# A change to a kernel

A Trainium2 kernel in Tile. Each change is traced through the code before it is run; then its result is given, and at the end why.

## The inputs

From the reference program:

~~~python
D_MODEL = 2048
BATCH = 1
SEQ = 256
DEPTH = 1
S5_WIDTH = D_MODEL // 2
S5_GROUP = 16
S5_GROUPS = S5_WIDTH // S5_GROUP
S5_STATE = 64
S5_DT_MIN = 0.001
S5_DT_MAX = 0.1
DN_HEADS = 8
DN_DK = 128
DN_DV = 128
DN_QK_WIDTH = DN_HEADS * DN_DK
DN_V_WIDTH = DN_HEADS * DN_DV
DN_CONV = 4
DN_CHUNK = 64
DN_DT_MIN = 0.001
DN_DT_MAX = 0.1
FFN_DIM = 5632
FFN_CONV = 3
NORM_EPS = 1e-6
OFF_U = S5_WIDTH
OFF_QKV = OFF_U + 2 * DN_QK_WIDTH + DN_V_WIDTH
OFF_Z = OFF_QKV + DN_V_WIDTH
OFF_BETA = OFF_Z + DN_HEADS
OFF_ALPHA = OFF_BETA + DN_HEADS
OFF_GS = OFF_ALPHA + D_MODEL
N_IN = OFF_GS + D_MODEL
SPLITS = [OFF_U, OFF_QKV, OFF_Z, OFF_BETA, OFF_ALPHA, OFF_GS]
D_MIX = D_MODEL
D_POOL = D_MIX // 2
POOL_WINDOWS = (2, 4, 8, 16)
N_POOL_GROUPS = len(POOL_WINDOWS)
POOL_GROUP_DIM = D_POOL // N_POOL_GROUPS
D_GLA = D_MIX - D_POOL
GLA_HEADS = 4
GLA_DV = D_GLA // GLA_HEADS
GLA_DK_TOTAL = D_GLA // 2
GLA_DK = GLA_DK_TOTAL // GLA_HEADS
GLA_GATE_RANK = 16
CHUNK = 64
D_FF = 5632
def setup_inputs(seed=0):
    out = dict(first_inputs(seed))
    for name, value in second_inputs(seed + 1).items():
        if name != "x":
            out[name + "_2"] = value
    return out
def setup_inputs(seed=0):
    import zlib
    import numpy as np
    out = dict(_drawn_inputs(seed))
    spreads = {}
    factors = {'mix_norm_w': 3.553,
     's5_log_dt': 32.184,
     's5_a_re': 64.0,
     's5_a_im': 32.008,
     's5_b_re': 44.0,
     's5_b_im': 46.04,
     's5_c_re': 44.688,
     's5_c_im': 45.016,
     'dn_norm_w': 7.213,
     'ffn_norm_w': 3.218,
     'ffn1_norm_2': 3.116,
     'b_alpha_2': 8.0,
     'gla_norm_2': 22.491,
     'ffn2_norm_2': 8.0,
     'final_norm_2': 8.491,
     'pool_scale_2': 3.169}
    for name, (base, spread) in spreads.items():
        noise = np.random.default_rng([zlib.crc32(name.encode()), seed]).standard_normal(out[name].shape)
        drawn = base * np.exp(spread * noise) if base else spread * noise
        out[name] = __import__('jax').numpy.asarray(drawn.astype(out[name].dtype))
    for name, factor in factors.items():
        out[name] = (out[name] * factor).astype(out[name].dtype)
    return out
~~~

## The kernel

This version passes the check below. Parts that the changes do not touch are left out, as marked.

~~~python
import math
from contextlib import ExitStack
import numpy as np
import concourse.bass as bass
import concourse.tile as tile
from concourse import mybir
from concourse._compat import with_exitstack
F32 = mybir.dt.float32
F32R = mybir.dt.float32r
I32 = mybir.dt.int32
AF = mybir.ActivationFunctionType
ALU = mybir.AluOpType
PSUM = bass.MemoryType.PSUM
P = 128
T = 256
D = 2048
KT = D // P
EPS = 1e-6
HEADS = 8
FT = 44
NS = 32
PC = {}
# ... lines 23 to 31 left out
NPC = _n
CC = {}
# ... lines 34 to 37 left out
NCC = _n
NC1 = P
@with_exitstack
def tile_kernel(ctx: ExitStack, tc: tile.TileContext, A, out, cfg=None):
# ... lines 42 to 45 left out
    const = ctx.enter_context(tc.tile_pool(name="const", bufs=1))
    wp = ctx.enter_context(tc.tile_pool(name="wp", bufs=3))
    hp = ctx.enter_context(tc.tile_pool(name="hp", bufs=2))
    xp = ctx.enter_context(tc.tile_pool(name="xp", bufs=1))
    ev = ctx.enter_context(tc.tile_pool(name="ev", bufs=2))
    pg = ctx.enter_context(tc.tile_pool(name="pg", bufs=4, space=PSUM))
    px = ctx.enter_context(tc.tile_pool(name="px", bufs=4, space=PSUM))
    def bank():
        return px.tile([P, 512], F32, tag="side", name="side")
    def v3(ap, b):
        return ap.rearrange("p (a b) -> p a b", b=b)
    prm = const.tile([P, NPC], F32, name="prm")
    def quarter(q, name, keep=None):
        t = xp.tile([P, 4, T], F32, tag=f"x{q}", name=f"{name}{q}")
        if keep is not None:
            keep.append(t)
        return [t[:, i, :] for i in range(4)]
    def load_w(src, n=1024):
        raw = wp.tile([P, n], F32, tag="wr", bufs=cfg.get("wr", 4), name="wr")
        sp.dma_start(out=raw, in_=src)
        return raw
    x0, xq0 = [], []
    for q in range(4):
        t = xp.tile([P, 4, T], F32, tag=f"x{q}", name=f"x{q}")
# ... lines 70 to 75 left out
    def par(name, i=0, n=1):
        o, _ = PC[name]
        return prm[:, o + i : o + i + n]
    ones_mean = const.tile([P, P], F32, name="ones_mean")
    pool_e.memset(ones_mean, 1.0 / D)
    ones = const.tile([P, P], F32, name="ones")
    pool_e.memset(ones, 1.0)
    epst = const.tile([P, 2], F32, name="epst")
    pool_e.memset(epst[:, 0:1], EPS)
    pool_e.memset(epst[:, 1:2], EPS * EPS * P)
    warm = const.tile([P, 2], F32, name="warm")
    def warm_sqrt():
        act.activation(warm, epst, AF.Sqrt)
    warm_sqrt()
    ident = const.tile([P, P], F32, name="ident")
    sp.dma_start(out=ident, in_=A["ident"])
    def split_w(src, n=1024):
        raw = load_w(src, n)
        hi = wp.tile([P, n], F32R, tag="wh", bufs=cfg.get("wh", 3), name="wh")
        lo = wp.tile([P, n], F32R, tag="wl", bufs=cfg.get("wl", 3), name="wl")
        with tc.high_priority(offset=cfg.get("hpo", 600)):
            act.copy(out=hi, in_=raw)
            dve.tensor_tensor(out=lo, in0=raw, in1=hi.bitcast(F32), op=ALU.subtract)
        return hi, lo
    def split_x(dst, src):
        act.copy(out=dst[:, 0, :], in_=src)
        dve.tensor_tensor(out=dst[:, 1, :], in0=src, in1=dst[:, 0, :].bitcast(F32), op=ALU.subtract)
    def mm3(ps, wh, wl, xt, first, last):
        pe.matmul(ps, wl, xt[:, 0, :], start=first, stop=False)
        pe.matmul(ps, wh, xt[:, 1, :], start=False, stop=False)
        pe.matmul(ps, wh, xt[:, 0, :], start=False, stop=last)
    def gemm(srcs, xts):
        ps = pg.tile([P, T], F32, tag="pt", name="pt")
        n = len(xts)
        k = 0
        for s in srcs:
            hi, lo = split_w(s)
            h3, l3 = v3(hi, P), v3(lo, P)
            for j in range(8):
                mm3(ps, h3[:, j, :], l3[:, j, :], xts[k], k == 0, k == n - 1)
                k += 1
        return ps
    def gemm2(srcs, xts):
        ps = pg.tile([P, 2, T], F32, tag="pt", name="pt2")
# ... lines 120 to 130 left out
    def low_half(ps, scale=1.0):
        t = ev.tile([P, T], F32, tag="e0", bufs=3, name="lowh")
        act.activation(t, ps[:, 1, :], AF.Copy, scale=scale)
        return t
    def join(o, ps):
        add(o, ps[:, 0, :], low_half(ps))
    def gemm_f32(raws, xs):
        ps = pg.tile([P, T], F32, tag="pt", name="pt")
        for i, raw in enumerate(raws):
            r3 = v3(raw, P)
            for j in range(8):
                k = 8 * i + j
                pe.matmul(ps, r3[:, j, :], xs[k], start=k == 0, stop=k == len(xs) - 1)
        return ps
    def rsqrt(r, s, t):
        act.activation(r, s, AF.Sqrt)
        dve.reciprocal(out=r, in_=r)
        mul(t, s, r)
        mul(t, t, r)
        ts(t, t, -0.5, ALU.mult, 1.5, ALU.add)
        mul(r, r, t)
    def rstd_of(acc, pre=None, ps=None):
# ... lines 153 to 155 left out
        r = ev.tile([P, T], F32, tag="rstd", bufs=2, name="rstd")
        a = ev.tile([P, T], F32, tag="e0", bufs=3, name="ra")
        b = ev.tile([P, T], F32, tag="e1", bufs=3, name="rb")
# ... lines 159 to 166 left out
    def square(k, xk, acc):
        if k == 0:
            act.activation(acc, xk, AF.Square)
        else:
            sq = ev.tile([P, T], F32, tag="sq", name="sq")
            act.activation(sq, xk, AF.Square)
            dve.tensor_tensor(out=acc, in0=acc, in1=sq, op=ALU.add)
    def rstd_tok(acc, pre=None, sb=True):
# ... lines 175 to 177 left out
        c = ev2.tile([P, 4, 2], F32, tag="rc", bufs=2, name="rc")
# ... lines 179 to 189 left out
        rd = ev2.tile([P, 2, P], F32, tag="rdg", bufs=1, name="rdg")
# ... lines 191 to 196 left out
        b = ev.tile([P, T], F32, tag="rstd", bufs=2, name="rstd")
# ... lines 198 to 200 left out
        def __init__(self):
            self.acc = None
        def add(self, k, xk):
            if k == 0:
                self.acc = new_acc()
            square(k, xk, self.acc)
            if k == KT - 2:
                act.activation(warm, self.acc[:, 0:2], AF.Sqrt)
        def rstd(self):
            return rstd_tok(self.acc)[0]
    def norm_block(k, xk, gain):
        g = par(gain, k)
        h = hp.tile([P, 2, T], F32R, tag=f"h{k}", name=f"h{k}")
        act.activation(h[:, 0, :], xk, AF.Copy, scale=g)
        dve.scalar_tensor_tensor(out=h[:, 1, :], in0=xk, scalar=g, in1=h[:, 0, :].bitcast(F32),
                                 op0=ALU.mult, op1=ALU.subtract)
        return h
    def new_acc():
        return ev2.tile([P, T], F32, tag="acc", bufs=2, name="acc")
    def scratch(i, shape, name):
        return hp.tile(shape, F32, tag=f"h{8 + i}", name=name)
    lanes = [[], []]
    side = lanes[0]
    credit = [0.0]
    def pump(n):
        credit[0] += n
        while credit[0] >= 1.0:
            credit[0] -= 1.0
            for lane in lanes:
                while lane:
                    try:
                        next(lane[0])
                        break
                    except StopIteration:
                        lane.pop(0)
    def drain():
        while any(lanes):
            pump(1)
    def mul(o, a, b):
        dve.tensor_tensor(out=o, in0=a, in1=b, op=ALU.mult)
    def add(o, a, b):
        dve.tensor_tensor(out=o, in0=a, in1=b, op=ALU.add)
    def sub(o, a, b):
        dve.tensor_tensor(out=o, in0=a, in1=b, op=ALU.subtract)
    def ts(o, a, s1, op0, s2=None, op1=None):
        if op1 is None:
            dve.tensor_scalar(out=o, in0=a, scalar1=s1, scalar2=None, op0=op0)
        else:
            dve.tensor_scalar(out=o, in0=a, scalar1=s1, scalar2=s2, op0=op0, op1=op1)
    def stt(o, a, s, b, op0, op1):
        dve.scalar_tensor_tensor(out=o, in0=a, scalar=s, in1=b, op0=op0, op1=op1)
    MAGIC = 12582912.0
    def exp_acc(o, src, tmp):
        xx, kk, r, p = tmp(), tmp(), tmp(), tmp()
        ts(xx, src, 89.0, ALU.min, -104.0, ALU.max)
        ts(kk, xx, 1.4426950408889634, ALU.mult, MAGIC, ALU.add)
        ts(kk, kk, -MAGIC, ALU.add)
        stt(r, kk, -0.693359375, xx, ALU.mult, ALU.add)
        stt(r, kk, 2.12194440e-4, r, ALU.mult, ALU.add)
        ts(p, r, 1.0 / 5040.0, ALU.mult)
# ... lines 261 to 264 left out
        ts(r, r, -MAGIC, ALU.add)
        sub(kk, kk, r)
        i1 = tmp(I32)
        ts(i1, r, 127.0, ALU.add, 8388608.0, ALU.mult)
# ... lines 269 to 272 left out
    def log1p_exp_negabs(o, src, tmp):
        e, z, z2 = o, tmp(), tmp()
        act.activation(e, src, AF.Abs)
        act.activation(e, e, AF.Exp, scale=-1.0)
        ts(z, e, 2.0, ALU.add)
        dve.reciprocal(out=z, in_=z)
        mul(z, z, e)
        mul(z2, z, z)
        ts(o, z2, 2.0 / 17.0, ALU.mult)
        for k in range(7, 0, -1):
            stt(o, o, 2.0 / (2 * k + 1), z2, ALU.add, ALU.mult)
        stt(o, o, 2.0, z, ALU.add, ALU.mult)
    def wsrc(name, b, n=2):
        return [A[name][n * b + i] for i in range(n)]
    mctx = ExitStack()
    mp = mctx.enter_context(tc.tile_pool(name="mp", bufs=1))
    xg = [scratch(i, [P, 2, T], "xg") for i in range(8)]
    xg = [t[:, i, :] for t in xg for i in range(2)]
    ps = bank()
    for q in range(4):
        sq = [hp.tile([P, 2, T], F32, tag=f"h{2 * q + i}", name="sq0") for i in range(2)]
        for k in range(4 * q, 4 * q + 4):
            act.activation(xg[k], x0[k], AF.Copy, scale=par("mix_norm", k))
        act.activation(sq[0], xq0[q][:, 0:2, :], AF.Square)
        mul(sq[1], xq0[q][:, 2:4, :], xq0[q][:, 2:4, :])
        add(sq[1], sq[1], sq[0])
        add(sq[0][:, 0, :], sq[1][:, 0, :], sq[1][:, 1, :])
        pe.matmul(ps[:, :T], ones_mean, sq[0][:, 0, :], start=q == 0, stop=q == 3)
    u = mp.tile([P, 8, T], F32, tag="g0", name="u")
    nu = cfg.get("nu", 4)
    first = [gemm_f32(raw0 if b == 0 else [load_w(s) for s in wsrc("w_u", b)], xg) for b in range(nu)]
    r0 = rstd_of(None, ps=ps)
    for b in range(nu):
        mul(u[:, b, :], first[b], r0)
    hs = []
    for k in range(KT):
        h = hp.tile([P, 2, T], F32R, tag=f"h{k}", name=f"h{k}")
        stt(x0[k], x0[k], par("mix_norm", k), r0, ALU.mult, ALU.mult)
        split_x(h, x0[k])
        hs.append(h)
    def gemm_u():
        for b in range(nu, 8):
            ps = gemm(wsrc("w_u", b), hs)
            act.copy(out=u[:, b, :], in_=ps)
    ys = [None] * 8
    def put_ys(kt):
        y = hp.tile([P, 2, T], F32R, tag=f"h{kt if kt < 4 else kt + 4}", name=f"ys{kt}")
        split_x(y, u[:, kt, :])
        ys[kt] = y
    cst = mctx.enter_context(tc.tile_pool(name="cst", bufs=1))
    cs_t = [cst.tile([P, NC1], F32, name="cs_t")]
    sp.dma_start(out=cs_t[0], in_=A["cst"][:, :NC1])
    def con(name, i=0, n=P):
        o = CC[name][0] + i * P
        return cs_t[0][:, o : o + n] if o < NC1 else cs_t[1][:, o - NC1 : o - NC1 + n]
    ea = cst.tile([P, 8], F32, name="ea")
    s5ctx = ExitStack()
    sp_ = s5ctx.enter_context(tc.tile_pool(name="s5", bufs=2))
    def s5():
        cw = 40
        cnt = [0]
        pts = [scratch(i, [P, 512], "s5p") for i in range(4)]
        def tmp(dt=F32, w=NS):
            i = cnt[0]
            cnt[0] += 1
            t = pts[i // 12][:, cw * (i % 12) : cw * (i % 12) + w]
            return t if dt is F32 else t.bitcast(dt)
        lr, li = par("s5_re", 0, NS), par("s5_im", 0, NS)
        dts = tmp(w=40)
        ldt = tmp(w=40)
        dve.tensor_copy(out=ldt[:, :NS], in_=par("log_dt", 0, NS))
        dve.tensor_copy(out=ldt[:, NS:], in_=par("a_log", 0, 8))
        exp_acc(dts, ldt, lambda dt=F32: tmp(dt, 40))
        dve.tensor_copy(out=ea, in_=dts[:, NS:])
        dt = dts[:, :NS]
        mag = cst.tile([P, NS], F32, name="mag")
        z = tmp()
        mul(z, lr, dt)
        exp_acc(mag, z, tmp)
        yield
        th, n, r, q2, odd, r2, s, c = (tmp() for _ in range(8))
        mul(th, li, dt)
        ts(n, th, 2.0 / math.pi, ALU.mult, MAGIC, ALU.add)
        ts(n, n, -MAGIC, ALU.add)
        c1 = 1.5703125
        c2 = float(np.float32(np.round((math.pi / 2 - c1) * 2.0**22) / 2.0**22))
        c3 = math.pi / 2 - c1 - c2
        stt(r, n, -c1, th, ALU.mult, ALU.add)
        stt(r, n, -c2, r, ALU.mult, ALU.add)
        stt(r, n, -c3, r, ALU.mult, ALU.add)
        ts(q2, n, 0.25, ALU.mult, -0.375, ALU.add)
        ts(q2, q2, MAGIC, ALU.add)
        ts(q2, q2, -MAGIC, ALU.add)
        stt(n, q2, -4.0, n, ALU.mult, ALU.add)
        ts(q2, n, 1.5, ALU.is_ge)
        stt(odd, q2, -2.0, n, ALU.mult, ALU.add)
        mul(r2, r, r)
        ts(s, r2, 1.0 / 362880.0, ALU.mult)
        for k in (-1.0 / 5040.0, 1.0 / 120.0, -1.0 / 6.0):
            stt(s, s, k, r2, ALU.add, ALU.mult)
        stt(s, s, 1.0, r, ALU.add, ALU.mult)
        ts(c, r2, -1.0 / 3628800.0, ALU.mult)
        for k in (1.0 / 40320.0, -1.0 / 720.0, 1.0 / 24.0, -0.5):
            stt(c, c, k, r2, ALU.add, ALU.mult)
        ts(c, c, 1.0, ALU.add)
        ev_, so, co = tmp(), tmp(), tmp()
        ts(ev_, odd, -1.0, ALU.mult, 1.0, ALU.add)
        t1, t2 = tmp(), tmp()
        mul(t1, s, ev_)
        mul(t2, c, odd)
        add(so, t1, t2)
        mul(t1, c, ev_)
        mul(t2, s, odd)
        add(co, t1, t2)
        ts(q2, q2, -2.0, ALU.mult, 1.0, ALU.add)
        mul(so, so, q2)
        ts(odd, odd, -2.0, ALU.mult, 1.0, ALU.add)
        mul(q2, q2, odd)
        mul(co, co, q2)
        yield
        nr, ni, den, kr, ki = th, n, r, tmp(), tmp()
        mul(nr, mag, co)
        ts(nr, nr, -1.0, ALU.add)
        mul(ni, mag, so)
        mul(den, lr, lr)
        mul(t1, li, li)
        add(den, den, t1)
        dve.reciprocal(out=den, in_=den)
        mul(t1, nr, lr)
        mul(t2, ni, li)
        add(kr, t1, t2)
        mul(kr, kr, den)
        mul(t1, ni, lr)
        mul(t2, nr, li)
        sub(ki, t1, t2)
        mul(ki, ki, den)
        pw = cst.tile([P, 3, 8, NS], F32, name="pw")
        def unit(l, cc, ss):
            mul(t1, cc, cc)
            mul(t2, ss, ss)
            add(t1, t1, t2)
            ts(t1, t1, -0.5, ALU.mult, 1.5, ALU.add)
            mul(pw[:, 0, l, :], cc, t1)
            mul(pw[:, 1, l, :], ss, t1)
            ts(pw[:, 2, l, :], pw[:, 1, l, :], -1.0, ALU.mult)
        unit(0, co, so)
        for l in range(1, 8):
            a, b = pw[:, 0, l - 1, :], pw[:, 1, l - 1, :]
            mul(co, a, a)
            mul(so, b, b)
            sub(co, co, so)
            mul(so, a, b)
            ts(so, so, 2.0, ALU.mult)
            unit(l, co, so)
        yield
        cc_ = mp.tile([P, NS, 2, 32], F32, tag="z", name="cmat")
        sp.dma_start(out=cc_, in_=A["s5_c"])
        w = mp.tile([P, 2, NS, 32], F32, tag="g1", name="wsm")
        krb = kr.unsqueeze(2).to_broadcast([P, NS, 32])
        kib = ki.unsqueeze(2).to_broadcast([P, NS, 32])
        ta, tb = w[:, 0], w[:, 1]
        mul(ta, cc_[:, :, 0, :], kib)
        mul(tb, cc_[:, :, 1, :], krb)
        mul(cc_[:, :, 0, :], cc_[:, :, 0, :], krb)
        for i in range(2):
            t3 = scratch(4 + i, [P, 16, 32], "t3")
            ci = cc_[:, 16 * i : 16 * i + 16]
            mul(t3, ci[:, :, 1, :], kib[:, 16 * i : 16 * i + 16])
            sub(ci[:, :, 0, :], ci[:, :, 0, :], t3)
        stt(cc_[:, :, 1, :], ta, -1.0, tb, ALU.mult, ALU.subtract)
        yield
        wr, wi = w[:, 0], w[:, 1]
        dve.memset(wr[:, :, 0:1], 1.0)
        dve.memset(wi[:, :, 0:1], 0.0)
        for l in range(5):
            n_ = 1 << l
            cb = pw[:, 0, l, :].unsqueeze(2).to_broadcast([P, NS, n_])
            sb = pw[:, 1, l, :].unsqueeze(2).to_broadcast([P, NS, n_])
            ta, tb = (scratch(4 + i, [P, NS, 16], "t3")[:, :, :n_] for i in range(2))
            mul(ta, wr[:, :, :n_], cb)
            mul(tb, wi[:, :, :n_], sb)
            sub(wr[:, :, n_ : 2 * n_], ta, tb)
            mul(ta, wr[:, :, :n_], sb)
            mul(tb, wi[:, :, :n_], cb)
            add(wi[:, :, n_ : 2 * n_], ta, tb)
        yield
        for kt in range(8):
            xs = [scratch(j, [P, 2, T], "xs") for j in range(4)]
            for j in range(4):
                s_ = 4 * kt + j
                bm = sp_.tile([P, 2, P], F32, tag="bm", bufs=2, name="bm")
                sp.dma_start(out=bm, in_=A["s5_b"][s_])
                pb = bank()
                p2 = v3(pb, T)
                for c in range(2):
                    pe.matmul(p2[:, c, :], bm[:, c, :], u[:, kt, :], start=True, stop=True)
                wt = sp_.tile([P, 2, T], F32, tag="wt", name="wt")
                act.copy(out=wt[:, :, 0:32], in_=w[:, :, s_, :])
                for l in range(5, 8):
                    n_ = 1 << l
                    tm = sp_.tile([P, 2, P], F32, tag="tm", name="tm")
                    cc1, ss1, ns1 = (pw[:, i, l, s_ : s_ + 1] for i in range(3))
                    act.activation(tm[:, 0, :n_], wt[:, 0, :n_], AF.Copy, scale=cc1)
                    act.activation(tm[:, 1, :n_], wt[:, 0, :n_], AF.Copy, scale=ss1)
                    stt(wt[:, 0, n_ : 2 * n_], wt[:, 1, :n_], ns1, tm[:, 0, :n_], ALU.mult, ALU.add)
                    stt(wt[:, 1, n_ : 2 * n_], wt[:, 1, :n_], cc1, tm[:, 1, :n_], ALU.mult, ALU.add)
                yield
                wre = wt[:, 0, :].unsqueeze(1).to_broadcast([P, 2, T])
                wim = wt[:, 1, :].unsqueeze(1).to_broadcast([P, 2, T])
                t1 = scratch(4, [P, 2, T], "t1")
                t2 = scratch(5, [P, 2, T], "t2")
                mul(t1, p2, wre)
                mul(t2, p2, wim)
                add(t1[:, 0, :], t1[:, 0, :], t2[:, 1, :])
                sub(t1[:, 1, :], t1[:, 1, :], t2[:, 0, :])
                yield
                zz = scratch(6, [P, 2, T], "zz")
                mb = mag[:, s_ : s_ + 1].to_broadcast([P, T])
                for c in range(2):
                    dve.tensor_tensor_scan(out=zz[:, c, :], data0=mb, data1=t1[:, c, :], initial=0.0,
                                           op0=ALU.mult, op1=ALU.add)
                t1 = scratch(4, [P, 2, T], "t1")
                t2 = scratch(5, [P, 2, T], "t2")
                mul(t1, zz, wre)
                mul(t2, zz, wim)
                sub(xs[j][:, 0, :], t1[:, 0, :], t2[:, 1, :])
                add(xs[j][:, 1, :], t1[:, 1, :], t2[:, 0, :])
                yield
            yp = bank()
            for c in range(2):
                for j in range(4):
                    pe.matmul(yp[32 * j : 32 * j + 32, :T], cc_[:, 4 * kt + j, c, :], xs[j][:, c, :],
                              start=c == 0, stop=c == 1, tile_position=(0, 32 * j))
            y = u[:, kt, :]
            stt(y, y, par("s5_d", kt), yp[:, :T], ALU.mult, ALU.add)
            act.activation(y, y, AF.Gelu)
            if kt < 4:
                put_ys(kt)
            yield
    side.append(s5())
    pump(cfg.get("pre", 5))
    gemm_u()
    if stop == "s5":
        drain()
        o = ev.tile([P, 8, T], F32, tag="dbg", bufs=1, name="dbg")
        for k in range(8):
            add(o[:, k, :], ys[k][:, 0, :].bitcast(F32), ys[k][:, 1, :].bitcast(F32))
            sp.dma_start(out=out[k], in_=o[:, k, :])
        s5ctx.close()
        mctx.close()
        return
    cpool = [None]
    def conv(ps, rstd, taps, n, dst):
        e = ps
        if rstd is not None:
            e = cpool[0].tile([P, T], F32, tag="e3", bufs=2, name="ce")
            join(e, ps)
            mul(e, e, rstd)
        act.activation(dst, e, AF.Copy, scale=taps(n - 1))
        for i in range(1, n):
            stt(dst[:, i:], e[:, : T - i], taps(n - 1 - i), dst[:, i:], ALU.mult, ALU.add)
    rate, rate2 = cfg.get("rate", 2), cfg.get("rate2", 4)
    qk, vv = [], []
    for hd in range(HEADS):
        t = mp.tile([P, 2, T], F32, tag=f"qk{hd}", name=f"qk{hd}")
        v = mp.tile([P, T], F32, tag=f"v{hd}", name=f"v{hd}")
        for part, dst in ((0, t[:, 1, :]), (1, t[:, 0, :]), (2, v)):
            b = 3 * hd + part
            if b % cfg.get("nat", 100) == cfg.get("nat", 100) - 1:
                ps = gemm_f32([load_w(s) for s in wsrc("w_qkv", b)], x0)
            else:
                ps = gemm(wsrc("w_qkv", b), hs)
            act.copy(out=dst, in_=ps)
            pump(rate)
        qk.append(t)
        vv.append(v)
    raw = wp.tile([P, KT * 16], F32, tag="wr", bufs=cfg.get("wr", 4), name="wba")
    sp.dma_start(out=raw, in_=A["w_ba"])
    bh = wp.tile([P, KT * 16], F32R, tag="wh", bufs=cfg.get("wh", 3), name="wbah")
    bl = wp.tile([P, KT * 16], F32R, tag="wl", bufs=cfg.get("wl", 3), name="wbal")
    act.copy(out=bh, in_=raw)
    sub(bl, raw, bh.bitcast(F32))
    ps = pg.tile([P, T], F32, tag="pt", name="pt")
    for k in range(KT):
        mm3(ps[:16, :], v3(bh, 16)[:, k, :], v3(bl, 16)[:, k, :], hs[k], k == 0, k == KT - 1)
    ba = cst.tile([16, T], F32, name="ba")
    act.copy(out=ba, in_=ps[:16, :])
    beta = cst.tile([P, 2, 8], F32, name="beta")
    gc = cst.tile([P, 2, 8], F32, name="gc")
    ngc = cst.tile([P, 2, 8], F32, name="ngc")
    negc = cst.tile([P, 2, 8], F32, name="negc")
    etl = cst.tile([P, 8], F32, name="etl")
    def dn_gates():
        pt = bank()
        p3 = v3(pt[:, :32], 16)
        for t in range(2):
            pe.transpose(p3[:, t, :], ba[:, P * t : P * t + P], ident[:16, :16])
        sm = cst.tile([P, 6, 2, 8], F32, name="sm")
        act.activation(beta, p3[:, :, 0:8], AF.Sigmoid)
        xa, g = sm[:, 0], sm[:, 1]
        add(xa, p3[:, :, 8:16], par("dt_bias", 0, 8).unsqueeze(1).to_broadcast([P, 2, 8]))
        cnt = [2]
        def tmp():
            cnt[0] += 1
            return sm[:, cnt[0] - 1].rearrange("p a b -> p (a b)")
        x2, g2 = (a.rearrange("p a b -> p (a b)") for a in (xa, g))
        log1p_exp_negabs(g2, x2, tmp)
        stt(g2, x2, 0.0, g2, ALU.max, ALU.add)
        stt(g, g, -1.0, ea.unsqueeze(1).to_broadcast([P, 2, 8]), ALU.mult, ALU.mult)
        yield
        pc = bank()
        pe.matmul(pc[:, :16], con("utri"), g2, start=True, stop=True)
        pe.matmul(pc[:, 16:24], ones, g[:, 0, :], start=True, stop=True)
        f = lambda a: a.rearrange("p a b -> p (a b)")
        dve.tensor_copy(out=f(gc), in_=pc[:, :16])
        ts(f(ngc), f(gc), -1.0, ALU.mult)
        act.activation(f(negc), f(gc), AF.Exp)
        ts(f(negc), f(negc), -1.0, ALU.mult)
        sub(etl, pc[:, 16:24], gc[:, 0, :])
        act.activation(etl, etl, AF.Exp)
        yield
    br = []
    for m in range(KT):
        ps = gemm(wsrc("w_gs", m), hs)
        if m % 4 == 0:
            br += quarter(m // 4, "br")
        t = br[m]
        act.activation(t, ps, AF.Sigmoid)
        pump(rate)
    zt = mp.tile([P, 8, T], F32, tag="zt", name="zt")
    for m in range(8):
        ps = gemm(wsrc("w_z", m), hs)
        act.activation(zt[:, m, :], ps, AF.Silu)
        pump(rate)
    gts = [hp.tile([P, 2, T], F32, tag=f"h{4 + i}", name=f"gd{i}") for i in range(4)]
    gts = [t[:, i, :] for t in gts for i in range(2)]
    def gate(m, t):
        ps = gemm(wsrc("w_gd", m), hs)
        act.activation(t, ps, AF.Sigmoid)
    for m in range(8):
        gate(m, gts[m])
        pump(rate)
    drain()
    for kt in range(4, 8):
        put_ys(kt)
    s5ctx.close()
    dctx = ExitStack()
    dp = dctx.enter_context(tc.tile_pool(name="dn", bufs=1))
    cs_t.append(dp.tile([P, NCC - NC1], F32, name="cs_d"))
    sp.dma_start(out=cs_t[1], in_=A["cst"][:, NC1:])
    dsc2 = mp.tile([P, 2048], F32, tag="z", name="dsc2")
    ydn = [None] * HEADS
    mean_v = cst.tile([P, P], F32, name="mean_v")
    pool_e.memset(mean_v, 1.0 / P)
    eps_q = cst.tile([P, P], F32, name="eps_q")
    pool_e.memset(eps_q, EPS * P)
    def bc4(a):
        return a.unsqueeze(1).to_broadcast([P, 4, P])
    def dn_pair(h0):
        ch = h0 // 2 % 2
        for h in range(h0, h0 + 2):
            for part, t in ((0, qk[h][:, 1, :]), (1, qk[h][:, 0, :]), (2, vv[h])):
                b = 3 * h + part
                c = ev.tile([P, T], F32, tag="e1", bufs=3, name="cc")
                conv(t, None, lambda i: par("dn_conv", 4 * b + i), 4, c)
                act.activation(t, c, AF.Silu)
            yield
        dtd, nt, x, xt, at = (v3(a, P) if a is not None else scratch(4 + ch, [P, 4, P], "dsc4")
                                 for a in dsl[4 * ch : 4 * ch + 4] + [None])
        qg = dp.tile([P, 2, P], F32, tag="qg", bufs=2, name="qg")
        ssk = dp.tile([P, 8, 4], F32, tag="ssk", bufs=2, name="ssk")
        for hh in range(2):
            h = h0 + hh
            gd = dp.tile([P, 2, P], F32, tag="gd", bufs=1, name="gd")
            for t in range(2):
                act.activation(gd[:, t, :], ident, AF.Copy, scale=gc[:, t, h : h + 1])
            gp = bank()
            g3 = v3(gp[:, :T], P)
            pe.matmul(gp[:, :T], ones, gd.rearrange("p a b -> p (a b)"), start=True, stop=True)
            for t in range(2):
                stt(dtd[:, 2 * hh + t, :], g3[:, t, :], ngc[:, t, h : h + 1], con("lowmask"), ALU.add, ALU.add)
            act.activation(qg[:, hh, :], g3[:, 1, :], AF.Exp)
            mul(qg[:, hh, :], qg[:, hh, :], qk[h][:, 1, P:])
        act.activation(dtd, dtd, AF.Exp)
        yield
        kqs = []
        for hh in range(2):
            h = h0 + hh
            kq = bank()
            kq4 = kq.rearrange("p (t c i) -> p t c i", t=2, c=2)
            kqs.append(kq4)
            for t in range(2):
                pe.matmul(kq4[:, t], qk[h][:, 0, P * t : P * t + P], qk[h][:, :, P * t : P * t + P],
                          start=True, stop=True)
                gj = dp.tile([P, P], F32, tag="junk", bufs=1, name="junk")
                dve.scalar_tensor_tensor(out=gj, in0=kq4[:, t, 0, :], scalar=1.0, in1=ident,
                                         op0=ALU.mult, op1=ALU.mult,
                                         accum_out=ssk[:, 0, 2 * hh + t : 2 * hh + t + 1])
        s_, nk, rk, rk2, brk, brk2, etk, tm = (ssk[:, i, :] for i in range(8))
        ts(s_, s_, EPS, ALU.add)
        act.activation(nk, s_, AF.Sqrt)
        dve.reciprocal(out=rk, in_=nk)
        mul(rk, rk, s_)
        add(nk, nk, rk)
        ts(nk, nk, 0.5, ALU.mult)
        dve.reciprocal(out=rk, in_=nk)
        dve.reciprocal(out=rk2, in_=s_)
        for hh in range(2):
            sl = slice(2 * hh, 2 * hh + 2)
            mul(brk[:, sl], rk[:, sl], beta[:, :, h0 + hh])
            mul(brk2[:, sl], rk2[:, sl], beta[:, :, h0 + hh])
            mul(etk[:, 2 * hh : 2 * hh + 1], rk[:, 2 * hh : 2 * hh + 1], etl[:, h0 + hh : h0 + hh + 1])
        for hh in range(2):
            for t in range(2):
                q = 2 * hh + t
                stt(nt[:, q, :], kqs[hh][:, t, 0, :], brk2[:, q : q + 1], dtd[:, q, :], ALU.mult, ALU.mult)
                stt(at[:, q, :], kqs[hh][:, t, 1, :], rk[:, q : q + 1], dtd[:, q, :], ALU.mult, ALU.mult)
        yield
        pt = bank()
        p4 = v3(pt, P)
        for q in range(4):
            pe.transpose(p4[:, q, :], nt[:, q, :], ident)
        stt(x, p4, -1.0, bc4(con("lev", 0)), ALU.mult, ALU.mult)
        add(x, x, bc4(ident))
        stt(xt, nt, -1.0, bc4(con("lev0t")), ALU.mult, ALU.mult)
        add(xt, xt, bc4(ident))
        yield
        for l in range(1, 7):
            pa = v3(bank(), P)
            for q in range(4):
                pe.matmul(pa[:, q, :], nt[:, q, :], x[:, q, :], start=True, stop=True)
            p1 = dtd
            mul(p1, pa, bc4(con("lev", l)))
            yield
            pb = v3(bank(), P)
            for q in range(4):
                pe.matmul(pb[:, q, :], p1[:, q, :], xt[:, q, :], start=True, stop=True)
            sub(xt, xt, pb)
            yield
            if l < 6:
                pc = v3(bank(), P)
                for q in range(4):
                    pe.transpose(pc[:, q, :], xt[:, q, :], ident)
                act.copy(out=x, in_=pc)
        for hh in range(2):
            h = h0 + hh
            pv = bank()
            pv3 = v3(pv, P)
            for t in range(2):
                pe.transpose(pv3[:, t, :], vv[h][:, P * t : P * t + P], ident)
            pe.transpose(pv3[:, 2, :], qk[h][:, 0, :P], ident)
            vt = v3(dsc2[:, 1024 + 512 * ch : 1408 + 512 * ch], P)
            q = 2 * hh
            for t in range(2):
                act.activation(vt[:, t, :], pv3[:, t, :], AF.Copy, scale=nk[:, q + t : q + t + 1])
            act.activation(vt[:, 2, :], pv3[:, 2, :], AF.Copy, scale=etk[:, q : q + 1])
            yield
            pu = bank()
            pu3 = v3(pu, P)
            st = x if hh == 0 else dtd
            vn0, s1, v1, vn1 = (st[:, i, :] for i in range(4))
            pe.matmul(pu3[:, 0, :], xt[:, q, :], vt[:, 0, :], start=True, stop=True)
            act.activation(vn0, pu3[:, 0, :], AF.Copy, scale=brk[:, q : q + 1])
            pe.matmul(pu3[:, 1, :], vt[:, 2, :], vn0, start=True, stop=True)
            act.copy(out=s1, in_=pu3[:, 1, :])
            yield
            pe.matmul(pu3[:, 2, :], qk[h][:, 0, P:], s1, start=True, stop=True)
            stt(v1, pu3[:, 2, :], negc[:, 1, h : h + 1], vt[:, 1, :], ALU.mult, ALU.add)
            pe.matmul(pu3[:, 3, :], xt[:, q + 1, :], v1, start=True, stop=True)
            act.activation(vn1, pu3[:, 3, :], AF.Copy, scale=brk[:, q + 1 : q + 2])
            yield
            po = bank()
            pe.matmul(po[:, :P], vn0, at[:, q, :], start=True, stop=True)
            pe.matmul(po[:, P:T], s1, qg[:, hh, :], start=True, stop=False)
            pe.matmul(po[:, P:T], vn1, at[:, q + 1, :], start=False, stop=True)
            sq = v3(dsc2[:, 512 * ch : 512 * ch + 512], T)
            act.activation(sq[:, 0, :], po[:, :T], AF.Square)
            act.activation(sq[:, 1, :], qk[h][:, 1, :], AF.Square)
            pr = bank()
            pe.matmul(pr[:, :T], eps_q, sq[:, 1, :], start=True, stop=False)
            pe.matmul(pr[:, :T], mean_v, sq[:, 0, :], start=False, stop=True)
            r = dp.tile([P, T], F32, tag="rd", bufs=2, name="rd")
            act.activation(r, pr[:, :T], AF.Sqrt, bias=epst[:, 1:2])
            dve.reciprocal(out=r, in_=r)
            mul(r, r, po[:, :T])
            stt(zt[:, h, :], r, par("dn_norm"), zt[:, h, :], ALU.mult, ALU.mult)
            y = mp.tile([P, 2, T], F32R, tag=f"qk{h}", name=f"ydn{h}")
            split_x(y, zt[:, h, :])
            ydn[h] = y
            yield
    dsc = [mp.tile([P, 4, 512], F32, tag=f"g{i}", name=f"dsc{i}") for i in range(2)]
    dsl = [d[:, i, :] for d in dsc for i in range(4)]
    side.append(dn_gates())
    pump(2)
    for h0 in range(0, HEADS, 2):
        lanes[h0 // 2 % 2].append(dn_pair(h0))
    for m in range(KT):
        pa = gemm(wsrc("w_glu", 2 * m, 1), ys[:8])
        pb = gemm(wsrc("w_glu", 2 * m + 1, 1), ys[:8])
        t = ev.tile([P, T], F32, tag="e0", bufs=3, name="glu")
        act.activation(t, pb, AF.Sigmoid)
        mul(t, pa, t)
        mul(br[m], br[m], t)
        pump(rate2)
    g2 = [hp.tile([P, 2, T], F32, tag=f"h{i}", name=f"ge{i}") for i in range(4)]
    gts += [t[:, i, :] for t in g2 for i in range(2)]
    for m in range(8, KT):
        gate(m, gts[m])
        pump(rate2)
    drain()
    mg = []
    for m in range(KT):
        gm = gts[m]
        ps = gemm(wsrc("w_dn", m, 1), ydn)
        t = ev.tile([P, T], F32, tag="e0", bufs=3, name="mg")
        mul(t, ps, gm)
        add(t, t, br[m])
        y = hp.tile([P, 2, T], F32R, tag=f"h{m}", name=f"mg{m}")
# ... lines 791 to 794 left out
    ev2 = ctx.enter_context(tc.tile_pool(name="ev2", bufs=2))
# ... lines 796 to 798 left out
    for m in range(KT):
        if m % 4 == 0:
            xi4 = ev2.tile([P, 4, T], F32, tag="xin", bufs=1, name="xin")
# ... lines 802 to 813 left out
    def ffn(up, down, hs, rstd, conv_w, scale, fin):
        with tc.tile_pool(name="hid", bufs=2) as hd:
            cpool[0] = hd
            late = [rstd]
            def up_group(c):
                tiles = []
                for i in range(max(8 * c - 4, 0), 8 * c + 4):
                    a = ev.tile([P, T], F32, tag="e1", bufs=3, name="fa")
                    b = ev2.tile([P, T], F32, tag="e2", bufs=2, name="fb")
# ... lines 823 to 836 left out
                    y = hd.tile([P, 2, T], F32R, tag=f"hid{i % 8}", name=f"hid{i}")
# ... lines 838 to 841 left out
            def put(m, ps, last):
                if scale is None:
                    lo = low_half(ps)
                    add(xs_[m], ps[:, 0, :], xs_[m])
                else:
                    lo = low_half(ps, scale)
                    stt(xs_[m], ps[:, 0, :], scale, xs_[m], ALU.mult, ALU.add)
                add(xs_[m], xs_[m], lo)
                if last:
                    fin(m)
            def down_group(c, tiles):
                if len(tiles) == 8:
                    for m in range(KT):
                        put(m, gemm2([A[down][KT * (c - 1) + 8 + m]], tiles), c == 5)
                    return
                for m2 in range(KT // 2):
                    hi, lo = split_w(A[down][m2])
                    h3, l3 = v3(hi, P), v3(lo, P)
                    for j in range(2):
                        ps = gemm2([(h3[:, 4 * j : 4 * j + 4, :], l3[:, 4 * j : 4 * j + 4, :])], tiles)
                        put(2 * m2 + j, ps, False)
            prev = up_group(0)
            for c in range(1, 6):
                cur = up_group(c)
                drain()
                down_group(c - 1, prev)
                prev = cur
            down_group(5, prev)
    h2 = [None] * KT
    n1, n2 = Norm(), Norm()
    def fin1(m):
        n1.add(m, xs_[m])
        act.activation(xs_[m], xs_[m], AF.Copy, scale=par("final_norm", m))
        h2[m] = norm_block(m, xs_[m], "ffn1_norm")
        n2.add(m, xs_[m])
    ffn("f_up", "f_down", hs, nrm.rstd, "ffn_conv", None, fin1)
    hs = h2
    def late1():
        r1, c1 = rstd_tok(n1.acc)
        r2, _ = rstd_tok(n2.acc, pre=c1)
        def scale_x():
            for k in range(KT):
                mul(xs_[k], xs_[k], r1)
                if k % 4 == 3:
                    yield
        side.append(scale_x())
        return r2
# ... lines 889 to 894 left out
    def fin2(m):
        h3[m] = norm_block(m, xs_[m], "mix_norm_2")
        n3.add(m, xs_[m])
# ... lines 898 to 904 left out
    gp_ = m2.enter_context(tc.tile_pool(name="gla", bufs=1))
    cst2 = gp_.tile([P, NC2], F32, name="cst2")
    sp.dma_start(out=cst2, in_=A["cst2"])
    wal = gp_.tile([16, 4, P], F32, name="wal")
    sp.dma_start(out=wal, in_=A["w_alpha"])
    wpl = gp_.tile([P, 4, 2, T], F32, name="wpl")
# ... lines 911 to 915 left out
    mean_g = gp_.tile([P, P], F32, name="mean_g")
    pool_e.memset(mean_g, 1.0 / 256.0)
    raw = wp.tile([P, KT * 16], F32, tag="wr", bufs=cfg.get("wr", 4), name="wgr")
    sp.dma_start(out=raw, in_=A["w_r"])
    bh = wp.tile([P, KT * 16], F32R, tag="wh", bufs=cfg.get("wh", 3), name="wgrh")
    bl = wp.tile([P, KT * 16], F32R, tag="wl", bufs=cfg.get("wl", 3), name="wgrl")
    act.copy(out=bh, in_=raw)
    sub(bl, raw, bh.bitcast(F32))
    ps = pg.tile([P, T], F32, tag="pt", name="pt")
    for k in range(KT):
        mm3(ps[:16, :], v3(bh, 16)[:, k, :], v3(bl, 16)[:, k, :], hs[k], k == 0, k == KT - 1)
    rm = n3.rstd()
    gr = gp_.tile([16, T], F32, name="gr")
    mul(gr, ps[:16, :], rm[:16, :])
    sg = gp_.tile([P, 8, T], F32, name="sg")
    ymix = [None] * KT
    def gla_head(hd, q, k, vts):
        lg = [scratch(i, [P, 2, T], "lg") for i in range(2)]
        xl, la = lg[0][:, 0, :], lg[0][:, 1, :]
        pa = bank()
# ... lines 936 to 938 left out
        def tmp():
            cnt[0] += 1
            return lg[1][:, cnt[0], :]
        log1p_exp_negabs(la, xl, tmp)
        stt(la, xl, 0.0, la, ALU.min, ALU.subtract)
        yield
        ex = [scratch(2 + i, [P, 2, T], "ex") for i in range(2)]
        qd, ki, kt, bc = ex[0][:, 0, :], ex[0][:, 1, :], ex[1][:, 0, :], ex[1][:, 1, :]
        dve.tensor_tensor_scan(out=bc, data0=reset, data1=la, initial=0.0, op0=ALU.mult, op1=ALU.add)
        bl_ = gp_.tile([P, 8], F32, tag="bl", bufs=2, name="bl")
        ts(bl_[:, 0:4], v3(bc, 64)[:, :, 63], 0.0625, ALU.mult)
        act.activation(bl_[:, 4:8], bl_[:, 0:4], AF.Exp)
        act.activation(qd, bc, AF.Exp, scale=0.0625)
        act.activation(ki, bc, AF.Exp, scale=-0.0625)
        for c in range(4):
            act.activation(kt[:, 64 * c : 64 * c + 64], bc[:, 64 * c : 64 * c + 64], AF.Exp, scale=-0.0625,
                           bias=bl_[:, c : c + 1])
        mul(qd, qd, q)
        mul(ki, ki, k)
        mul(kt, kt, k)
        qp = gp_.tile([P, 3, P], F32, tag="qp", bufs=2, name="qp")
        pool_e.memset(qp, 0.0)
# ... lines 961 to 965 left out
        for t in range(2):
            pe.transpose(pb[:, P * t : P * t + P], kt[:, P * t : P * t + P], ident)
        ktt = gp_.tile([P, 3, P], F32, tag="ktt", bufs=2, name="ktt")
        for c in range(3):
            t = c // 2
            act.activation(ktt[:, c, :], pb[:, P * t : P * t + P], AF.Copy, scale=half[:, c % 2 : c % 2 + 1])
        pv = v3(bank(), T)
        for t in range(2):
            for f in range(2):
                pe.transpose(pv[:, t, P * f : P * f + P], vts[f][:, P * t : P * t + P], ident)
        vt = scratch(4, [P, 2, T], "vtg")
        act.copy(out=vt, in_=pv)
        yield
# ... lines 979 to 981 left out
        sc = gp_.tile([P, 2, P], F32, tag="sc", bufs=2, name="sc")
# ... lines 983 to 985 left out
        st = gp_.tile([P, 3, T], F32, tag="st", bufs=1, name="st")
# ... lines 987 to 996 left out
        for f in range(2):
# ... lines 998 to 1002 left out
            pe.matmul(po3[:, f, P:T], st[:, 2, fs], qp[:, 2, :], start=False, stop=True)
        sq = scratch(5, [P, 2, T], "sqg")
        act.activation(sq, po3, AF.Square)
        pr = bank()
        for f in range(2):
            pe.matmul(pr[:, :T], mean_g, sq[:, f, :], start=f == 0, stop=f == 1)
        r = gp_.tile([P, T], F32, tag="rg", bufs=2, name="rg")
# ... lines 1010 to 1015 left out
    for hd in range(4):
        hq = gp_.tile([P, T], F32, name=f"gq{hd}")
        hk = gp_.tile([P, T], F32, name=f"gk{hd}")
        hv = [gp_.tile([P, T], F32, name=f"gv{hd}_{f}") for f in range(2)]
        for j, t in enumerate((hq, hk, *hv)):
            ps = gemm(wsrc("w_gla", 4 * hd + j), hs)
            if j == 0:
# ... lines 1023 to 1028 left out
    def pool_group(g, up):
        w = 1 << g
        cur = up
        for i in range(g + 1):
            n = 1 << i
            nx = gp_.tile([P, 2, 16 + T], F32, tag="pw", bufs=2, name="pw")
# ... lines 1035 to 1037 left out
        pl = gp_.tile([P, 2, T], F32, tag="pl", bufs=1, name="pl")
        mul(pl, cur[:, :, 16:], v3(rcnt, T)[:, g, :].unsqueeze(1).to_broadcast([P, 2, T]))
        sub(pl, pl, up[:, :, 16:])
        pp = v3(bank(), T)
        for d in range(2):
            for c in range(2):
                pe.matmul(pp[:, d, :], wpl[:, g, c, P * d : P * d + P], pl[:, c, :], start=c == 0, stop=c == 1)
            y = hp.tile([P, 2, T], F32R, tag=f"h{2 * g + d}", name=f"yp{g}_{d}")
            s_ = par("pool_scale", 2 * g + d)
            act.activation(y[:, 0, :], pp[:, d, :], AF.Copy, scale=s_)
            stt(y[:, 1, :], pp[:, d, :], s_, y[:, 0, :].bitcast(F32), ALU.mult, ALU.subtract)
            ymix[2 * g + d] = y
    for g in range(4):
        up = gp_.tile([P, 2, 16 + T], F32, tag="up", bufs=2, name="up")
# ... lines 1052 to 1057 left out
    for m in range(8):
# ... lines 1059 to 1061 left out
        pump(1)
    drain()
    h4 = [None] * KT
    for m in range(KT):
        ps = gemm([A["w_om"][2 * m]], ymix[:8])
        add(xs_[m], ps, xs_[m])
    for m in range(8):
        y = hp.tile([P, 2, T], F32R, tag=f"h{8 + m}", name=f"yg{m}")
# ... lines 1070 to 1083 left out
    def fin3(m):
        n5.add(m, xs_[m])
        act.activation(xs_[m], xs_[m], AF.Copy, scale=par("final_norm_2", m))
    ffn("f2_up", "f2_down", hs, n4.rstd, None, 0.5, fin3)
    r, _ = rstd_tok(n5.acc, sb=False)
# ... lines 1089 to 1094 left out
def layout(i):
    f = {k: np.asarray(v) for k, v in i.items()}
    def kn(w):
        k, n = w.shape
        a = w.reshape(k // 1024, 8, P, n // P, P).transpose(3, 0, 2, 1, 4)
        return np.ascontiguousarray(a).reshape(-1, P, 1024)
    def vec(v):
        return v.reshape(-1, P).T
# ... lines 1103 to 1110 left out
    def blocks(w):
        return w.reshape(w.shape[0], -1, P).transpose(2, 1, 0)
    qkv = np.stack([np.arange(P) + P * (h + 8 * part) for h in range(HEADS) for part in range(3)]).reshape(-1)
    F = FT * P
# ... lines 1115 to 1117 left out
    def st(a):
        return a.reshape(NS, 2, 64).transpose(1, 2, 0).reshape(P, NS)
# ... lines 1120 to 1125 left out
    c = np.zeros((2, 64, NS, 2, 2, 16), np.float32)
    for r, n in enumerate(("s5_c_re", "s5_c_im")):
        a = f[n][0].reshape(NS, 2, 16, 64)
        for g in range(2):
            c[g, :, :, r, g, :] = a[:, g].transpose(2, 0, 1)
    o["s5_c"] = c.reshape(P, NS, 2, 32)
    b = np.zeros((8, 4, 4, 2, 16, 2, 2, 64), np.float32)
    for r, n in enumerate(("s5_b_re", "s5_b_im")):
        a = f[n][0].reshape(8, 4, 2, 64, 16)
        for j in range(4):
# ... lines 1136 to 1138 left out
    def cols(w, *parts):
        return w[:, np.concatenate([np.arange(a, b) for a, b in parts])]
# ... lines 1141 to 1144 left out
    def narrow(a):
        return np.ascontiguousarray(a.reshape(KT, P, 16).transpose(1, 0, 2)).reshape(P, KT * 16)
# ... lines 1147 to 1153 left out
    def down(a):
        main = a[4 * P :].reshape(5, 8, P, KT, P).transpose(0, 3, 2, 1, 4).reshape(-1, P, 1024)
        head = a[: 4 * P].reshape(4, P, 8, 2, P).transpose(2, 1, 3, 0, 4).reshape(-1, P, 1024)
        return np.concatenate([head, main])
# ... lines 1158 to 1174 left out
def consts2():
    c = np.zeros((P, NC2), np.float32)
    i, j = np.arange(P)[:, None], np.arange(P)[None, :]
    c[:, 0:P] = ((i <= j) & (i // 64 == j // 64)).astype(np.int32).view(np.float32)
    t = np.arange(T)
    c[:, P : P + T] = t % 64 != 0
    for g in range(4):
        c[:, P + T + g * T : P + 2 * T + g * T] = 1.0 / np.minimum(t + 1, 2 << g)
    c[:, P + 5 * T] = np.arange(P) < 64
    c[:, P + 5 * T + 1] = np.arange(P) >= 64
    return c
# ... lines 1186 to 1188 left out
    def put(name, m, k=0):
        c[:, CC[name][0] + k * P : CC[name][0] + (k + 1) * P] = m
# ... lines 1191 to 1199 left out
def kernel(**inputs):
# ... lines 1201 to 1204 left out
    aps = {n[3:]: nc.dram_tensor(n, a.shape, mybir.dt.from_np(a.dtype), kind="ExternalInput").ap()
           for n, a in arrays.items()}
    out = nc.dram_tensor("out", (KT, P, T), F32, kind="ExternalOutput").ap()
# ... lines 1208 to 1213 left out
~~~

## The check

Each version is built for the chip and then run in the instruction-level simulator with its race detector on. The run must end, and the outputs must be finite and agree with the reference within bounds. A version can fail by a data race, a semaphore race, a deadlock, NaN or inf, wrong values, a read of memory that it has not written, or a refusal by the build. The simulator fills memory that was never written with NaN and refuses most reads of bytes that still belong to an earlier tile. Tile gives a tile its slot at its first write; tiles of one tag take their slots in the order in which the code first writes them, while other ready work may be reordered; a deadlock over slots is found when the kernel is built.

## Change 1, to the kernel above

~~~diff
--- before.py
+++ after.py
@@ -457,7 +457,8 @@
             add(wi[:, :, n_ : 2 * n_], ta, tb)
         yield
         for kt in range(8):
-            xs = [scratch(j, [P, 2, T], "xs") for j in range(4)]
+            xa = [scratch(j, [P, 2, T], "xa") for j in range(4)]
+            xb = [scratch(4 + j, [P, 2, T], "xb") for j in range(4)]
             for j in range(4):
                 s_ = 4 * kt + j
                 bm = sp_.tile([P, 2, P], F32, tag="bm", bufs=2, name="bm")
@@ -479,35 +480,32 @@
                 yield
                 wre = wt[:, 0, :].unsqueeze(1).to_broadcast([P, 2, T])
                 wim = wt[:, 1, :].unsqueeze(1).to_broadcast([P, 2, T])
-                t1 = scratch(4, [P, 2, T], "t1")
-                t2 = scratch(5, [P, 2, T], "t2")
+                t1, t2 = (hp.tile([P, 2, T], F32, tag=f"h{i}", name="t12") for i in (3 * (j % 2), 1))
                 mul(t1, p2, wre)
                 mul(t2, p2, wim)
                 add(t1[:, 0, :], t1[:, 0, :], t2[:, 1, :])
                 sub(t1[:, 1, :], t1[:, 1, :], t2[:, 0, :])
                 yield
-                zz = scratch(6, [P, 2, T], "zz")
+                zz = hp.tile([P, 2, T], F32, tag="h2", name="zz")
                 mb = mag[:, s_ : s_ + 1].to_broadcast([P, T])
                 for c in range(2):
                     dve.tensor_tensor_scan(out=zz[:, c, :], data0=mb, data1=t1[:, c, :], initial=0.0,
                                            op0=ALU.mult, op1=ALU.add)
-                t1 = scratch(4, [P, 2, T], "t1")
-                t2 = scratch(5, [P, 2, T], "t2")
-                mul(t1, zz, wre)
-                mul(t2, zz, wim)
-                sub(xs[j][:, 0, :], t1[:, 0, :], t2[:, 1, :])
-                add(xs[j][:, 1, :], t1[:, 1, :], t2[:, 0, :])
+                mul(xa[j], zz, wre)
+                mul(xb[j], zz, wim)
                 yield
             yp = bank()
-            for c in range(2):
+            cre, cim = cc_[:, 4 * kt : 4 * kt + 4, 0, :], cc_[:, 4 * kt : 4 * kt + 4, 1, :]
+            cneg = sp_.tile([P, 4, 32], F32, tag="cneg", bufs=1, name="cneg")
+            act.activation(cneg, cre, AF.Copy, scale=-1.0)
+            for i, (cm, xx) in enumerate(((cre, [t[:, 0, :] for t in xa]), (cneg, [t[:, 1, :] for t in xb]),
+                                          (cim, [t[:, 1, :] for t in xa]), (cim, [t[:, 0, :] for t in xb]))):
                 for j in range(4):
-                    pe.matmul(yp[32 * j : 32 * j + 32, :T], cc_[:, 4 * kt + j, c, :], xs[j][:, c, :],
-                              start=c == 0, stop=c == 1, tile_position=(0, 32 * j))
+                    pe.matmul(yp[32 * j : 32 * j + 32, :T], cm[:, j, :], xx[j],
+                              start=i == 0, stop=i == 3, tile_position=(0, 32 * j))
             y = u[:, kt, :]
             stt(y, y, par("s5_d", kt), yp[:, :T], ALU.mult, ALU.add)
             act.activation(y, y, AF.Gelu)
-            if kt < 4:
-                put_ys(kt)
             yield
     side.append(s5())
     pump(cfg.get("pre", 5))
@@ -610,11 +608,12 @@
         ps = gemm(wsrc("w_gd", m), hs)
         act.activation(t, ps, AF.Sigmoid)
     for m in range(8):
+        if m == 7:
+            drain()
+            for kt in range(8):
+                put_ys(kt)
         gate(m, gts[m])
         pump(rate)
-    drain()
-    for kt in range(4, 8):
-        put_ys(kt)
     s5ctx.close()
     dctx = ExitStack()
     dp = dctx.enter_context(tc.tile_pool(name="dn", bufs=1))
~~~

### Trace

1. The diff, hunk by hunk.
 - Loop head: `xs` (four `scratch` tiles, tags h8..h11) becomes `xa` (h8..h11) and `xb` (h12..h15), all [P,2,T] F32.
 - Inner body: `t1` moves to h0 or h3, `t2` to h1 and `zz` to h2. The second `t1`/`t2` pair and the combining `sub`/`add` go. `xa[j]` and `xb[j]` hold the raw products.
 - Tail of each kt: a new tile `cneg` [P,4,32] in `sp_`, bufs=1. Eight matmuls become sixteen, in four passes into bank `yp`.
 - `put_ys` for kt<4 leaves the loop.
 - Gate loop: `drain()` and all eight `put_ys` run before `gate(7, ...)` rather than half after the loop.

2. Algebra. Formerly `xs[j][:,0]` = zr·wr − zi·wi and `xs[j][:,1]` = zi·wr + zr·wi, multiplied by c=0 and c=1 of `cc_`. Now xa[0] = zr·wr, xa[1] = zi·wr, xb[0] = zr·wim, xb[1] = zi·wim. The passes give cre·xa[0] + (−cre)·xb[1] + cim·xa[1] + cim·xb[0], which is the same sum. The list order in the diff is `cre, xa[0]`, `cneg, xb[1]`, `cim, xa[1]`, `cim, xb[0]`, so signs and halves agree. The combination moves from DVE to the accumulator; the terms have the same sizes, so only fp32 rounding differs.

3. Indices. For kt=0, `cre` covers `cc_` rows 0..3; for kt=3, rows 12..15; for kt=7, rows 28..31 of NS=32. `cm[:, j, :]` is [P,32], with unit steps inside, for `cc_` slices and for `cneg` alike. Each `xx[j]` is [P,256]. Output `yp[32j:32j+32, :256]` has M=32, with `tile_position=(0, 32*j)`. These are the shapes of the old matmuls.

4. Do the interleaved accumulation groups clear each other? For i=0, j runs 0..3 with start=True; then i=1..3 accumulate. The Trainium skill states that on trn2 a starting matmul clears the bits of its bank only in the 32-partition quadrants it writes. Each j owns one quadrant, so the start at j=1 leaves quadrant 0 alone. All four use the full 128 rows, so no two row tiles meet in one bank. The single reader, the `stt` on `yp`, follows the i=3 matmuls through Tile's dependency. The question is closed by one quadrant per j, with `start=i == 0, stop=i == 3` within one j.

5. Are h0..h3 free for `t1`, `t2`, `zz`? hp has two slots per tag. On h0 the first writes go: `sq0` (q=0), `hs[0]`, then `t1`. `sq0` dies at its `ones_mean` matmul, while `hs[0]` lives to the last `gate` after the GLU loop. One slot remains. By j: j=0 takes h0, h1, h2; j=1 takes h3, h1, h2; j=2 takes h0 again. `t1` of j=0 is last read by its scan, `t2` by its `sub`, and `zz` by `mul(xb[0], zz, wim)`, all earlier in code than the next writer on that tag. At kt=3 and kt=7 the pattern is identical. No earlier scratch occupant waits on a later writer on its tag.

6. The generator `for i in (3 * (j % 2), 1)` has its iterable evaluated at once with the current j and is unpacked at once; tags are h0,h1 or h3,h1. The old `t1`/`t2` names in `s5` were slices of `pts`, used in `kr`/`ki` and `unit` before the loop; the rebinding meets no later reader of those.

7. h8..h15. First writes on h8: `xg`, `hs[8]`, `pts[0]`, then `xa[0]`. `xg` ends with the `first` gemms. `pts` carries `kr` and `ki` last, read by `mul(t3, ...)` and the products before the kt loop; `mag` and `pw` live in `cst`. h12 and h13 carry `t3` up to the `wr`/`wi` doubling, also before the loop. h14 and h15 carry only `xg` and `hs`. So `xb[2]` and `xb[3]` find a slot.

8. Does the cross-iteration reuse close a cycle? At kt=1, `xa[0]` is first written after kt=0's sixteen matmuls in code. Those need `cc_`, `cneg`, `xa`, `xb` and `yp`, none of which depends on kt=1. `cneg` with one slot waits likewise on kt=0's pass 1. This costs overlap only.

9. Every element written before read? `mul(xa[j], zz, wre)` and `mul(xb[j], zz, wim)` write whole [P,2,T] tiles for j=0..3 before the tail. Both scans write `zz[:, 0]` and `zz[:, 1]`. `cneg` is written whole by `act.activation(cneg, cre, AF.Copy, scale=-1.0)`. `wre`/`wim` come from `wt`, filled 0:32 and doubled to 256 as before.

10. Moved `put_ys`. It reads `u[:, kt, :]` after Gelu. `drain()` at m=7 empties the only lane generator, so in code all eight Gelus precede. `u` sits in tag g0; the next g0 tile is `dsc[0]`, first written in `dn_pair`, later. The first reader of `ys` is the `w_glu` gemm, later too. No reader of `ys[0..3]` lay between the old and new places, except the `stop == "s5"` branch. That would find None, but `stop` is set in omitted lines, and that branch returns early and is a debugging exit.

11. Slots for the `ys` tiles. ys0..ys3 go to h0..h3 beside `hs`: the last `t1`/`t2`/`zz` users precede in code. ys4..ys7 go to h8..h11, where the last `xa` was read by kt=7's matmuls. gts occupy h4..h7, untouched by the new tags. Afterwards `gate(7)` reads `hs` and writes the second half of the h7 gate tile already slotted at m=6. Later `dsc4` takes h12/h13 once `xb` ends, and `ge0..3` take h0..h3 after the GLU loop has read `ys`. Code order alone satisfies every slot, so no deadlock is found.

12. Pump count: yields per kt stay 3·4+1, and any remainder is drained. The removed later `drain()` had no other generator to run: `dn_gates` is appended only afterwards. `s5ctx.close()` still follows all its users.

13. Space. `cneg` adds 512 bytes. The s5 pool is bm 2048 + wt 4096 + tm 2048 + cneg 512 = 8704 bytes. The dn pool replaces it after close under the same outer pools: qg 2048, ssk 256, gd 1024, junk 512, rd 2048, plus `cs_d` with at least lowmask, seven `lev` and `lev0t`, 9·512 = 4608, together 10496. The passing code already fits that larger one.

14. Engine legality. The new DVE products have two SBUF inputs starting at partition 0. `mul(t1, p2, wre)` keeps one PSUM input. The ACT copy is SBUF to SBUF. The matmul operands are F32 on both sides.

15. Weighing: no fault follows from the printed lines. The riskiest new access is the reuse of h0..h3 for `t1`, `t2` and `zz` beside the live `hs`; it is closed by deferring every `put_ys` behind `drain()` at `if m == 7`, so `ys` takes those slots only after s5 has ended. A pass is forecast.

Verdict before the run: it passes the check (chance of passing: 90 in 100).

### Result

The version passed the check.

## Why change 1 passed

A near version deadlocked:

~~~text
DeadlockException: Deadlock detected!
Tile cneg_1941 (needed by I-1942, InstActivation from kernel.py::501) is waiting for a slot of tag 'cneg' (without tag= or offset=, a tile's tag is its name) of pool 's5' (bufs=1); all of that tag's slots are held by cneg_1401.
Tile dsc2_5697 (needed by I-6579, InstActivation from kernel.py::751) is waiting for a slot of tag 'z' of pool 'mp' (bufs=1); all of that tag's slots are held by cmat_517.
Tile wt_1151 (needed by I-1152, InstTensorCopy from kernel.py::471) is waiting for a slot of tag 'wt' (without tag= or offset=, a tile's tag is its name) of pool 's5' (bufs=2); all of that tag's slots are held by wt_897, wt_992.
[cut]
~~~

From that version to this one:

~~~diff
--- before.py
+++ after.py
@@ -459,5 +459,5 @@
         for kt in range(8):
             xa = [scratch(j, [P, 2, T], "xa") for j in range(4)]
-            xb = [scratch(j, [P, 2, T], "xb") for j in range(4)]
+            xb = [scratch(4 + j, [P, 2, T], "xb") for j in range(4)]
             for j in range(4):
                 s_ = 4 * kt + j
@@ -481,6 +481,5 @@
                 wre = wt[:, 0, :].unsqueeze(1).to_broadcast([P, 2, T])
                 wim = wt[:, 1, :].unsqueeze(1).to_broadcast([P, 2, T])
-                t1 = scratch(4, [P, 2, T], "t1")
-                t2 = scratch(5, [P, 2, T], "t2")
+                t1, t2 = (hp.tile([P, 2, T], F32, tag=f"h{i}", name="t12") for i in (3 * (j % 2), 1))
                 mul(t1, p2, wre)
                 mul(t2, p2, wim)
@@ -488,5 +487,5 @@
                 sub(t1[:, 1, :], t1[:, 1, :], t2[:, 0, :])
                 yield
-                zz = scratch(6, [P, 2, T], "zz")
+                zz = hp.tile([P, 2, T], F32, tag="h2", name="zz")
                 mb = mag[:, s_ : s_ + 1].to_broadcast([P, T])
                 for c in range(2):
@@ -508,6 +507,4 @@
             stt(y, y, par("s5_d", kt), yp[:, :T], ALU.mult, ALU.add)
             act.activation(y, y, AF.Gelu)
-            if kt < 4:
-                put_ys(kt)
             yield
     side.append(s5())
@@ -612,9 +609,10 @@
         act.activation(t, ps, AF.Sigmoid)
     for m in range(8):
+        if m == 7:
+            drain()
+            for kt in range(8):
+                put_ys(kt)
         gate(m, gts[m])
         pump(rate)
-    drain()
-    for kt in range(4, 8):
-        put_ys(kt)
     s5ctx.close()
     dctx = ExitStack()
~~~

Most of these tags have one free slot. `hp` has two slots per tag, and `hs` keeps one on every tag until the last `w_gd` gemm. Each iteration holds eight products until its sixteen matmuls, so `xb = [scratch(4 + j, ...)]` must keep them off the `xa` tags.

The near version wrote `xb = [scratch(j, ...)]`. Tag `h8` then needed `hs[8]`, `xa[0]` and `xb[0]` in two slots. `xa[0]` goes free only after matmuls that include `xb[0]`'s; `hs[8]` goes free only after gates 8 to 15, whose `ge` tiles follow the `ys` tiles on `h0` to `h3`, and those need s5's output. The message fits: `cneg_1401` is held for unfinished matmuls, `wt_897` and `wt_992` likely wait on the blocked `xb` products, and `cmat_517` stalls `dsc2`.

Moving `xb` alone would clash with `t1`, `t2` and `zz` on `h12` to `h14`. They therefore go to `h0` to `h3`, and `put_ys`, which would fill those slots, goes behind `drain()` (partial variants not run). The rule, a slot taken at first write and freed after the last access, comes from Tile; the message fits it. This deadlock yields no program, so nothing reaches a chip.

The trace in hindsight. Step 5 decided it: it counted `hs[0]` as one occupant of `h0`, left one slot for `t1`, and released each scratch tile before its next writer. Step 7 put the eight products on eight tags, step 8 ruled out a wait of kt=0 on kt=1, and steps 10 and 11 kept `ys` off `h0` to `h3` until the drain. Recounting gives 13 yields per kt, 8704 bytes and 10496 bytes, as stated. Step 10's `stop` remark and step 13's make-up of `cs_d` rested on left-out lines. The result settles the slot, space and algebra doubts for the run checked.

To carry over. When a change makes more scratch tiles live at once on shared pool tags, count per tag every tile alive together, long-lived operands included, against `bufs`, and check that no holder's release depends on the tile that waits. Where scratch moves onto another tag, check also that later long-lived writers of that tag come after it ends.
